# A change to a kernel

A Trainium2 kernel in raw Bass. Each change is traced through the code before it is run; then its result is given, and at the end why.

## The inputs

From the reference program:

~~~python
D_MODEL = 1024
BATCH = 1
SEQ = 256
DEPTH = 2
N_BRANCH = 4
HEAD_DIM = 64
BRANCH_WIDTH = D_MODEL // N_BRANCH
N_HEADS = BRANCH_WIDTH // HEAD_DIM
NORM_EPS = 1e-6
RW_DECAY_LORA = 64
RW_AAA_LORA = 64
RW_GATE_LORA = 128
RW_DECAY_SCALE = 0.606531
RW_LN_EPS = 64e-5
SB_BLOCK = 128
RET_CHUNK = 128
RET_GN_EPS = 1e-5
ROPE_BASE = 10000.0
CONV_WIDTH = 31
CONV_LN_EPS = 1e-5
D_FF = 2816
N_EXPERTS = 8
TOP_K = 2
D_FF_EXPERT = 1408
MOE_BLOCK = 256
RW_IN = 3 * BRANCH_WIDTH + RW_DECAY_LORA + RW_AAA_LORA + RW_GATE_LORA
SB_IN = 3 * BRANCH_WIDTH
RET_IN = 4 * BRANCH_WIDTH
CONV_IN = 2 * BRANCH_WIDTH
N_IN = RW_IN + SB_IN + RET_IN + CONV_IN
MIX_SPLITS = [RW_IN, RW_IN + SB_IN, RW_IN + SB_IN + RET_IN]
RW_SPLITS = [BRANCH_WIDTH, 2 * BRANCH_WIDTH, 3 * BRANCH_WIDTH,
             3 * BRANCH_WIDTH + RW_DECAY_LORA, 3 * BRANCH_WIDTH + RW_DECAY_LORA + RW_AAA_LORA]
N_A_LAYERS = DEPTH // 2
N_B_LAYERS = DEPTH - N_A_LAYERS
LRU_WIDTH = D_MODEL
LRU_HEADS = 8
def setup_inputs(seed=0):
    out = dict(first_inputs(seed))
    for name, value in second_inputs(seed + 1).items():
        if name != "x":
            out[name + "_2"] = value
    return out
def setup_inputs(seed=0):
    import zlib
    import numpy as np
    out = dict(_drawn_inputs(seed))
    spreads = {}
    factors = {'rw_k_k': 3.069,
     'rw_ln_b': 8.0,
     'conv_b': 4.878,
     'conv_ln_b': 8.0,
     'a_norm_2': 5.052,
     'a_gate_b_2': 8.0,
     'kv_norm_2': 8.0,
     'k_norm_2': 8.0,
     'cmp_pos_2': 28.139,
     'cmp_b1_2': 51.428,
     'cmp_b2_2': 37.368,
     'b_norm_2': 8.0,
     'b_gate_b_2': 64.0,
     'q_norm_2': 8.0,
     'f_norm_2': 3.169}
    for name, (base, spread) in spreads.items():
        noise = np.random.default_rng([zlib.crc32(name.encode()), seed]).standard_normal(out[name].shape)
        drawn = base * np.exp(spread * noise) if base else spread * noise
        out[name] = __import__('jax').numpy.asarray(drawn.astype(out[name].dtype))
    for name, factor in factors.items():
        out[name] = (out[name] * factor).astype(out[name].dtype)
    return out
~~~

## The kernel

This version passes the check below. Parts that the changes do not touch are left out, as marked.

~~~python
from contextlib import ExitStack
import numpy as np
import concourse.bass as bass
from concourse import mybir
F32 = mybir.dt.float32
F32R = mybir.dt.float32r
I32 = mybir.dt.int32
U32 = mybir.dt.uint32
ALU = mybir.AluOpType
ACT = mybir.ActivationFunctionType
AX = mybir.AxisListType.X
P = 128
T = 256
TT = T // P
D = 1024
KT = D // P
HD = 64
NH = 4
NHQ = 16
G = 4
# ... lines 21 to 33 left out
CB, CS = 32, 16
NC = (T - CB) // CS + 1
# ... lines 36 to 54 left out
def stages():
# ... lines 56 to 58 left out
    return [*mixers(0), ("dense", 2 * PART_UNITS, False), *mixers(1), ("moe", NE * PART_UNITS, False),
            ("lru_in", 8, False), ("lru_gate", 1, True), ("out2", NPROJ, True), ("f0", 2 * PART_UNITS, False),
            ("kv", 6, False), ("query_a", 2, False), ("cmp", 4, True), ("query_b", 2, False),
            ("out3", NPROJ, False), ("f1", 2 * PART_UNITS, False)]
WIDE_STAGES = ("dense", "moe", "f0", "f1")
WORK = 23336
class Units:
    def __init__(self):
        self.first, self.raw, self.cols, self.slot, self.high = {}, [], [], [], []
# ... lines 68 to 71 left out
        for name, count, raw in stages():
            self.first[name] = len(self.raw)
            for i in range(count):
# ... lines 75 to 85 left out
                slot = oldest(slot_user, slots)
                last = wide and i % PART_UNITS == PART_UNITS - 1 and FT % 2
                loads[slot] += 1
                self.raw.append(raw)
                self.cols.append(D if last else UNIT)
                self.slot.append(slot)
                self.slot_before.append(slot_user.get(slot))
                self.landing.append(16 * loads[slot])
                slot_user[slot] = g
# ... lines 95 to 104 left out
    def at(self, name, i=0):
        return self.first[name] + i
# ... lines 107 to 112 left out
    place, at = {}, 0
# ... lines 114 to 117 left out
CONSTS, N_CONSTS = columns([
    ("ident", P), ("rms_eps", 1), ("rw_eps", 1), ("ln_eps", 1), ("shift", 1), ("minus_shift", 1), ("one", 1),
    ("head_sum", P), ("head_mean", P), ("ones", P), ("strict", P), ("causal", P),
    ("suffix", P), ("levels", LEVELS * P), ("swap", P), ("cos", T), ("sin", T), ("cos_cmp", NC),
    ("sin_cmp", NC), ("decay", NH * T), ("not_before", P), ("causal_add", T + P), ("cmp_add", TT * NC),
    ("cmp_keep", TT * NC), ("experts", NE), ("slots", CAP)])
# ... lines 124 to 134 left out
def constant_arrays():
    c = np.zeros((P, N_CONSTS), np.float32)
    def put(name, a):
        at, n = CONSTS[name]
# ... lines 139 to 165 left out
    cmp_last = np.arange(NC) * CS + CB - 1
# ... lines 167 to 186 left out
def parameter_array(a):
    c = np.zeros((P, N_PARAMS), np.float32)
    def put(name, v, rows=slice(0, P)):
        at, n = PARAMS[name]
# ... lines 191 to 216 left out
    put("cmp_b2v", a["cmp_b2_2"][1][None, :], slice(0, 1))
# ... lines 218 to 222 left out
    put("gate_b", a["b_gate_b_2"][0][None, :], slice(0, 1))
# ... lines 224 to 227 left out
def weight_stream(a):
    units = []
# ... lines 230 to 255 left out
    for l in range(2):
# ... lines 257 to 261 left out
        for half in (BRANCH_ORDER[:2], BRANCH_ORDER[2:]):
            for b in half:
                narrow(a["w_gate"][l, b])
            for b in half:
                add(rows(a["w_branch"][l, b]))
        output(a["w_out"][l])
        if l == 0:
            for h in range(2):
                s = slice(h * FE, h * FE + FE)
# ... lines 271 to 274 left out
    def ffn(l):
        for h in range(2):
            s = slice(h * FE, h * FE + FE)
# ... lines 278 to 295 left out
        self.sem, self.names, self.count = sem, names, 0
    def at(self, name, rnd=0):
        return rnd * len(self.names) + self.names.index(name) + 1
    def mark(self, ins, name, rnd=0):
# ... lines 300 to 305 left out
        self.eng, self.sem, self.count = eng, sem, 0
# ... lines 307 to 315 left out
    def run(self, ins, steps=None, name=None, rnd=0):
        if steps is None:
            self.count += 1
            ins.then_inc(self.sem, 1)
            self.eng.wait_ge(self.sem, self.count)
        else:
            self.eng.wait_ge(steps.sem, steps.mark(ins, name, rnd))
def build(nc, stream, consts_in, params_in, x_in, out):
    units = Units()
    assert units.count == stream.shape[0]
    with ExitStack() as ctx:
# ... lines 327 to 359 left out
        with ExitStack() as shared:
            queries_at = 18944
            shared.enter_context(nc.sbuf_tensor("up_to_queries", [P, queries_at], F32))
# ... lines 363 to 365 left out
        banks = ctx.enter_context(nc.psum_tensor("banks", [P, 8, 512], F32))
# ... lines 367 to 369 left out
        def par(name, i=0, n=1, rows=slice(0, P)):
            at, _ = PARAMS[name]
            return params[rows, at + i:at + i + n]
        def w(at, *dims, rows=slice(0, P)):
            n = 1
            for d in dims:
                n *= d
            ap = work[rows, at:at + n]
            return ap if len(dims) == 1 else ap.rearrange(
                "p (a b) -> p a b" if len(dims) == 2 else "p (a b c) -> p a b c", **dict(zip("abc", dims)))
        def bank(b, n=1, rows=slice(0, P)):
            return banks[rows, b:b + n, :].rearrange("p a b -> p (a b)")
# ... lines 382 to 388 left out
        def half(r):
            return slice(HD * r, HD * r + HD)
# ... lines 391 to 417 left out
        chosen, slot, gate_of = (w(WORK - 96 + 32 * i, TT, 16) for i in range(3))
        KC, EXW, HIDN, KR, KD, VSW, QR, GA, KCM, VCM = 0, 2048, 3968, 4224, 6272, 8320, 9344, 11392, 11520, 11584
        HB, KSQ, QSQ = 12288, 14336, 16896
# ... lines 421 to 439 left out
        RW_A = Steps(sem("rw_scalar"), "lora", "sigmoids", "norm", "exps", "rows", *[f"T{n}" for n in range(1, LEVELS)],
# ... lines 441 to 452 left out
        merged_hi, merged_lo = sem("merged_hi"), sem("merged_lo")
# ... lines 454 to 475 left out
        KV_V = Steps(sem("kv_vector"), "windows", "k_squares", "k_normed", "k_rope", "cmp_squares", "cmp_normed",
                     "cmp_rope", "v_cmp")
        KV_P = Steps(sem("kv_products"), "k_mean", "k_rot", "k_cmp", "cmp_mean", "cmp_rot",
                     "v_cmp")
        KV_A = Steps(sem("kv_scalar"), "k_norm", "hidden0", "hidden1", "k_cmp", "k_copies", "cmp_norm")
        Q_P = Steps(sem("q_products"), "mean0", "rot0", "gates", "mean1", "rot1")
        Q_A = Steps(sem("q_scalar"), "input", "out0", "out1", "norm0", "out2", "out3", "gates", "norm1")
        Q_V = Steps(sem("q_vector"), "input", "input_lo", "squares0", "normed0", "rope0", "squares1", "normed1", "rope1")
        at_scores, at_turned, at_out = sem("at_scores"), sem("at_turned"), sem("at_out")
        at_masked, at_probs = sem("at_masked"), sem("at_probs")
        at_exps, at_copied = sem("at_exps"), sem("at_copied")
        CA_P = Steps(sem("cmp_at_products"), "scores")
        CA_V = Steps(sem("cmp_at_vector"), "shifted", "probs")
        CA_A = Steps(sem("cmp_at_scalar"), "exps")
        FIRST_EXPERT = {"dense": 0, "moe": 2, "f0": 2 + NE, "f1": 4 + NE}
        MOE_UNITS = PART_UNITS
        SPLIT = {"dense": 0, "f0": 1, "f1": 2}
        SPLIT_NORMS = (0, 1, 2, 4, 5, 6, 7)
        NORM_BANKS = {0: ((0, 1, 6, 7), (2, 3, 4, 5)), 2: ((0, 1, 6, 7), (2, 3, 4, 5)), 4: ((0, 1, 4, 5), (2, 3, 6, 7)),
                      1: ((0, 1, 4, 5), (2, 3, 6, 7)), 5: ((0, 1, 4, 5), (2, 3, 6, 7)), 7: ((0, 1, 4, 5), (2, 3, 6, 7))}
        def norm_tile(n, a, k):
            if n in NORM_BANKS:
                return bank(NORM_BANKS[n][a][k // 2])[:, (k % 2) * P:(k % 2) * P + P]
            return bank(2 * a + k // 4)[:, (k % 4) * P:(k % 4) * P + P]
        def input_part(n, a, q):
            return 8 * SPLIT_NORMS.index(n) + 4 * a + q + 1
        def ffn_tile_added(n, a, c):
            after = FIRST_EXPERT[{2: "moe", 4: "f0", 6: "f1"}[n]]
            return 4 * after + 1 - 4 + 2 * a + c + 1
# ... lines 505 to 511 stand in the diff
            return grid(bank(6)[:, 2 * P * (u % 2):2 * P * (u % 2) + 2 * P], 2)
        def at_part(part, u):
            g, a = u // TT, u % TT
            return part[:, 2 * g:2 * g + 2, a * P:a * P + P]
        def at_cmp_t(u):
            return w(19968 + 512 * (u % 2), 512, rows=slice(0, NC))
        CMP_S = 20992
        def ring_of(g):
            r = units.slot[g]
            return (ring[:, r, :] if r < RING_FIXED else more[:, r - RING_FIXED, :])[:, 0:units.cols[g]]
        def lo_of(g):
            r = units.slot[g]
            return (ring_lo[:, r, :] if r < RING_FIXED else more_lo[:, r - RING_FIXED, :])[:, 0:units.cols[g]]
        def hi_of(g):
            r = units.high[g]
            return (high[:, r, :] if r < HIGH_FIXED else more_high[:, r - HIGH_FIXED, :])[:, 0:units.cols[g]]
        def parts_of(g, at, n):
            return [v[:, at:at + n] for v in (hi_of(g), lo_of(g))]
        ATTENDED = 2 * 4
        block = ctx.enter_context(nc.Block())
        @block.sync
        def _(sp):
            for a in range(TT):
                sp.dma_start(x[:, a, :], x_in[0, a * P:a * P + P, :]).then_inc(x_loaded[a], 16)
            sp.dma_start(consts[:, 0:FIRST_CONSTS], consts_in[:, 0:FIRST_CONSTS]).then_inc(first_loaded, 16)
            sp.dma_start(params[:, 0:KT], params_in[:, 0:KT]).then_inc(first_loaded, 16)
            WORK_FREE = {units.at("dense"): (merged_lo, 4), units.at("moe"): (merged_lo, 8),
                         units.at("f0"): (LR_V.sem, LR_V.at("done1")),
                         units.at("f1"): (merged_lo, ATTENDED + 2 * G)}
            for l in range(2):
                WORK_FREE[units.at(f"out{l}")] = (RW_P.sem, RW_P.at("y", l))
            def load(g):
# ... lines 544 to 547 left out
                sp.dma_start(ring_of(g), stream[g, :, 0:units.cols[g]]).then_inc(landed[units.slot[g]], 16)
# ... lines 549 to 591 left out
        def _(act):
            chain = Chain(act, a_chain)
            run = chain.run
            def f(out_, in_, func, **kw):
                return act.activation(out_, in_, func, **kw)
# ... lines 597 to 627 left out
            def split(g):
                act.wait_ge(landed[units.slot[g]], units.landing[g])
                if units.high_before[g] is not None:
                    act.wait_ge(unit_used, units.high_before[g] + 1)
                f(hi_of(g), ring_of(g), ACT.Copy).then_inc(unit_hi, 1)
            def norm_after_ffn(n, gain, first):
                if n:
                    split(first)
                square(n, 0, 0)
                if n:
                    split(first + 1)
# ... lines 639 to 642 left out
                if n == 0:
                    split(first)
                norm_out(n, 1, gain)
                if n == 0:
                    split(first + 1)
                split(first + 2)
            def norm_after_project(n, gain, first=None):
                square(n, 0, 0)
                square(n, 0, 1)
                if first is not None:
                    split(first)
                    split(first + 1)
# ... lines 655 to 674 left out
            def rw_lora(l):
                act.wait_ge(RW_V.sem, RW_V.at("mixed", l))
                run(f(w(INV + 3584, T, rows=half(0)), w(MX + 6 * T, T, rows=half(0)), ACT.Tanh))
# ... lines 678 to 686 left out
            def rw_exps(l):
                act.wait_ge(RW_V.sem, RW_V.at("decays", l))
                run(f(w(PT, 512), w(INV + 2560, 512), ACT.Exp, bias=const("shift")))
                run(f(w(INV + 3072, 512), w(INV + 2048, 512), ACT.Exp, scale=-1.0, bias=const("minus_shift")))
                run(f(w(PT + 1536, 512), w(INV + 2048, 512), ACT.Exp, bias=const("shift")))
                run(f(small[:, 8:10], w(INV + 2048, 2, T)[:, :, P - 1], ACT.Exp), RW_A, "exps", l)
# ... lines 693 to 707 left out
            def side(l, name):
                if name[:-1] == "sb_scores":
# ... lines 710 to 714 left out
                    run(f(ln, ln, ACT.Exp, scale=-1.0))
                    run(f(ln, ln, ACT.Ln, bias=const("one")), SB_A, f"ln{r}", l)
                elif name[:-1] == "sb_suffix":
                    r = int(name[-1])
                    act.wait_ge(SB_V.sem, SB_V.at(f"logs{r}", l))
                    run(f(w(Z_AT[r], PAIR), w(Z_AT[r], PAIR), ACT.Exp), SB_A, f"weights{r}", l)
# ... lines 721 to 734 left out
            def mixers(l):
                first = units.at(f"win{l}")
                for q in range(4):
                    win(l, q)
                    split(first + q + 3)
                rw_lora(l)
                win(l, 4)
                split(first + 7)
                win(l, 5)
                run(f(w(PT + 20 * T, 512), w(PT + 20 * T, 512), ACT.Sigmoid), CV_A, "sigmoid", l)
                split(first + 8)
                rw_sigmoids(l)
                win(l, 6)
                split(first + 9)
                rw_exps(l)
                win(l, 7)
                split(first + 10)
                win(l, 8)
                split(first + 11)
                rw_rows(l)
                for q in range(9, NWIN):
                    win(l, q)
                    split(first + q + 3)
                    if q == 10:
                        sb_roots(l)
                for n in range(LEVELS):
# ... lines 761 to 765 left out
                    if n:
                        gate(l, n - 1)
                        if n + 2 < 8:
                            split(units.gate(l, n + 2))
# ... lines 770 to 774 left out
                split(units.gate(l, 8))
                rw_back(l, "u1")
                split(units.gate(l, 9))
                split(units.gate(l, 10))
                gate(l, 8)
                split(units.gate(l, 11))
                rw_dev(l)
                for n in range(9, 13):
                    gate(l, n)
                    split(units.gate(l, n + 3))
# ... lines 785 to 788 left out
                split(units.at(f"out{l}"))
# ... lines 790 to 792 left out
                split(out0 + 1)
                split(out0 + 2)
# ... lines 795 to 798 left out
                split(out0 + 3)
            def ffn_split(name):
                base = units.at(name)
                ready = [2]
                def split_to(u):
                    while ready[0] <= min(u, 2 * PART_UNITS - 1):
                        split(base + ready[0])
# ... lines 806 to 826 left out
            def moe_split(g):
                if g < NE * PART_UNITS:
                    split(units.at("moe") + g)
# ... lines 830 to 890 left out
            def lru():
                run(f(small[:, 16:24], par("a_lambda", 0, KT), ACT.Abs))
                run(f(small[:, 16:24], small[:, 16:24], ACT.Exp, scale=-1.0), LR_A, "lambda")
                first = units.at("lru_in")
                for q in range(8):
# ... lines 896 to 903 left out
                    if q < 5:
                        split(first + q + 3)
                act.wait_ge(LR_V.sem, LR_V.at("rate"))
                for i in range(2):
# ... lines 908 to 917 left out
                    for h in heads:
                        r = w(R_AT + h * T, T)
                        f(w(A_AT + h * T, T), r, ACT.Exp, scale=small[:, 48 + h:49 + h])
                        ins = f(w(TH_AT + h * T, T), r, ACT.Tanh, scale=small[:, 56 + h:57 + h])
                    run(ins, LR_A, f"exps{i}")
# ... lines 923 to 927 left out
            def keys_and_queries():
                first = units.at("kv")
                for n in range(6):
                    act.wait_ge(unit_used, first + n + 1)
                    if n < 2:
                        src = grid(banks[:, 4 + n, :], 2)
                        dst = w(KC + 1024 * n, G, T)
                        for r in range(2):
                            f(dst[0:HD, r::2, :], src[half(r), :, :], ACT.Copy)
                            ins = f(dst[HD:P, r::2, 0:T - 1], src[half(r), :, 1:T], ACT.Copy)
                    elif n < 4:
                        ins = f(w(KR + 512 * (n - 2), 512), banks[:, 4 + n, :], ACT.Copy)
                    else:
                        ins = f(w(VSW, TT, 512)[:, :, 256 * (n - 4):256 * (n - 4) + 256], grid(banks[:, n, :], 2), ACT.Copy)
                    chain.to(ins, kv_out, n + 1)
                    if n == 0:
                        act.wait_ge(Q_V.sem, Q_V.at("input"))
                        run(f(hb_hi[:, :, :], w(HB, KT, T), ACT.Copy), Q_A, "input")
                    if n < 5:
                        split(first + n + 3)
# ... lines 948 to 952 left out
                split(units.at("query_b"))
                query_norm(0)
                hidden_layer(1)
                split(units.at("query_b", 1))
                query(2)
                act.wait_ge(KV_P.sem, KV_P.at("k_cmp"))
                run(f(w(KCM, G * NC), bank(2)[:, 0:G * NC], ACT.Identity, bias=par("cmp_b2k")), KV_A, "k_cmp")
                act.wait_ge(KV_V.sem, KV_V.at("k_rope"))
                for b in range(2):
                    for d in range(2):
                        for r in range(2):
                            ins = f(w(KD + 1024 * b, G, T)[half(d), r::2, :], w(KR + 512 * b, 2, T)[half(r), :, :], ACT.Copy)
                run(ins, KV_A, "k_copies")
                query(3)
                act.wait_ge(KV_P.sem, KV_P.at("cmp_mean"))
                run(f(w(EXW, G * NC), bank(3)[:, 0:G * NC], ACT.Sqrt, bias=const("rms_eps")), KV_A, "cmp_norm")
                act.wait_ge(Q_P.sem, Q_P.at("gates"))
                run(f(w(GA, 96), bank(0)[:, 0:96], ACT.Sigmoid), Q_A, "gates")
                query_norm(1)
                for i in range(3):
                    split(units.at("out3", i))
            def hidden_layer(v):
                act.wait_ge(unit_used, units.at("cmp", 2 * v + 1) + 1)
                for m in range(2):
                    ins = f(w(HIDN + 128 * v + 64 * m, G * NC), bank(v)[:, 64 * m:64 * m + G * NC],
                            ACT.Gelu_apprx_tanh, bias=par("cmp_b1", 2 * v + m))
                run(ins, KV_A, f"hidden{v}")
            def query_unit(q):
                return units.at("query_a", q) if q < 2 else units.at("query_b", q - 2)
            def query(q):
                act.wait_ge(unit_used, query_unit(q) + 1)
                run(f(w(QR + 512 * q, 512), banks[:, Q_BANK[q], :], ACT.Copy), Q_A, f"out{q}")
            def query_norm(i):
                act.wait_ge(Q_P.sem, Q_P.at(f"mean{i}"))
                run(f(w(QSQ + 1024 * i, 1024), bank(Q_BANK[2 * i], 2), ACT.Sqrt, bias=const("rms_eps")), Q_A, f"norm{i}")
            def at_exp(k):
# ... lines 989 to 995 stand in the diff
                g, a, b = TASKS[k]
                act.wait_ge(at_turned, k + 1)
                if k >= 4:
                    act.wait_ge(at_out, k // 2 - 1)
                n = 4 * P * (a + 1)
                if b == 0:
                    f(at_cmp_t(k // 2), bank(7, rows=slice(0, NC)), ACT.Copy)
                f(at_t(k)[:, 0:n], bank(4, 2)[:, 0:n], ACT.Copy).then_inc(at_copied, 1)
            def at_store(u):
# ... lines 1005 to 1020 stand in the diff
                mixers(l)
                norm_after_project(2 * l + 1, f"norm_ffn{l}", None if l else units.at("dense"))
                if l == 0:
                    ffn_split("dense")
                else:
                    act.wait_ge(RT_V.sem, RT_V.at("gap"))
                    run(f(small[:, 4:6], small[:, 6:8], ACT.Exp), RT_A, "exp")
                    act.wait_ge(RT_V.sem, RT_V.at("flag"))
                    with act.If(act.value_load(crowded[0:1, 0:1], min_val=0, max_val=1) == 0):
                        experts_short()
                    with act.Else():
                        experts_crowded()
            norm_after_ffn(4, "a_norm", units.at("lru_in"))
            lru()
            norm_after_project(5, "f_norm0", units.at("f0"))
            ffn_split("f0")
            norm_after_ffn(6, "kv_norm", units.at("kv"))
            keys_and_queries()
            attention()
            norm_after_project(7, "f_norm1", units.at("f1"))
            ffn_split("f1")
        @block.tensor
        def _(pe):
            def mm(out_, lhsT, rhs, start=True, stop=True, **kw):
                return pe.matmul(out_, lhsT, rhs, start=start, stop=stop, **kw)
            def split_mm(out_, lhsT, rhs, start, stop):
                mm(out_, lhsT[0], rhs[0], start, False)
                mm(out_, lhsT[0], rhs[1], False, False)
                return mm(out_, lhsT[1], rhs[0], False, stop)
            INPUT = (h_hi, h_lo)
            LOWER = (hb_hi, hb_lo)
# ... lines 1052 to 1054 left out
            def raw_ready(g):
                pe.wait_ge(landed[units.slot[g]], units.landing[g])
# ... lines 1057 to 1111 left out
            def chunk(at, h, c):
                return w(at + (h // 2) * T + c * P, P, rows=half(h % 2))
            AT_, BT_, KT_, RT_ = PT, PT + 512, PT + 1024, PT + 1536
            def rw_lora(l):
                pe.wait_ge(RW_A.sem, RW_A.at("lora", l))
                for j in range(2):
                    mm(bank(0)[:, j * T:j * T + T], par(f"w2a2{l}", j * P, P, half(0)), w(INV + 3584, T, rows=half(0)))
                for j in range(2):
                    mm(bank(1)[:, j * T:j * T + T], par(f"w2a2{l}", j * P, P, half(1)), w(MX + 6 * T, T, rows=half(1)))
# ... lines 1121 to 1146 left out
            def block_products(n, b, lhs, rhs):
                for m in range(8):
# ... lines 1149 to 1152 left out
                    for r in range(P // side_):
                        at, rows = m * P + r * side_, slice(r * side_, r * side_ + side_)
# ... lines 1155 to 1175 left out
            def rw_w(l, c):
# ... lines 1177 to 1180 left out
                for h in range(NH):
# ... lines 1182 to 1184 left out
                    if c:
                        ins = mm(o, chunk(AT_, h, 1), w(MX + 768 + (h // 2) * HD, HD, rows=half(h % 2)),
# ... lines 1187 to 1194 left out
            def rw_state(l):
                pe.wait_ge(RW_A.sem, RW_A.at("u0", l))
                for h in range(NH):
                    o = bank(4, rows=half(h % 2))[:, (h // 2) * HD:(h // 2) * HD + HD]
# ... lines 1199 to 1202 left out
            def rw_y(l):
                pe.wait_ge(RW_A.sem, RW_A.at("u1", l))
                for h in range(NH):
                    for c in range(2):
                        o = bank(3, rows=half(h % 2))[:, (h // 2) * T + c * P:(h // 2) * T + c * P + P]
# ... lines 1208 to 1210 left out
                        if c:
                            ins = mm(o, w(MX + 768 + (h // 2) * HD, HD, rows=half(h % 2)), chunk(RT_, h, 1),
# ... lines 1213 to 1220 left out
            def scores(q, k, r):
                for t in range(2):
                    mm(bank(4)[:, t * T:t * T + T], w(k + t * T, P, rows=half(r)), w(q + t * T, T, rows=half(r)))
                for t in range(2):
                    ins = mm(bank(5)[:, t * P:t * P + P], w(k + t * T + P, P, rows=half(r)),
                             w(q + t * T + P, P, rows=half(r)))
                return ins
            def weighted(v0):
                for h in range(NH):
                    r, t = h % 2, h // 2
                    o = bank(4, rows=half(r))[:, t * T:t * T + T]
# ... lines 1232 to 1291 left out
                pe.wait_ge(RW_A.sem, RW_A.at("rows", l))
# ... lines 1293 to 1296 left out
            def sb_scales(l):
                pe.wait_ge(SB_V.sem, SB_V.at("scales", l))
                for i in range(8):
                    for r in range(2):
                        spread = sb_scale[:, 2 * i + r:2 * i + r + 1].to_broadcast([P, HD])
                        ins = mm(bank(4, 2, rows=half(r))[:, i * P:i * P + P], spread, const("ident"))
# ... lines 1303 to 1576 left out
            def hidden_layer(v):
# ... lines 1578 to 1582 left out
                for m in range(2):
                    for j in range(CB // 2):
                        ins = mm(bank(v)[:, 64 * m:64 * m + G * NC], raw_rows(first + j // 8, 8)[:, j % 8, m * P:m * P + P],
                                 w(EXW + 960 * v + j * G * NC, G * NC), j == 0, j == CB // 2 - 1)
# ... lines 1587 to 1603 left out
            def keys_and_queries():
# ... lines 1605 to 1625 left out
                for m in range(2):
                    ins = mm(bank(2)[:, 0:G * NC], par("cmp_w2k", m * P, P), w(HIDN + 64 * m, G * NC), m == 0, m == 1)
# ... lines 1628 to 1631 left out
                KV_P.mark(mm(bank(3)[:, 0:G * NC], const("head_mean"), w(EXW, G * NC)), "cmp_mean")
                for a in range(TT):
                    o = bank(0)[:, a * 48:a * 48 + 48]
                    for k in range(KT):
                        mm(o, w(HB, KT, T)[:, k, a * P:a * P + P], par("gate_w", k * 48, 48), k == 0, False)
                    at, _ = CONSTS["ones"]
                    ins = mm(o, consts[0:1, at:at + P], par("gate_b", 0, 48, slice(0, 1)), False, True)
# ... lines 1639 to 1641 left out
                KV_P.mark(mm(bank(2)[:, 0:G * NC], const("swap"), w(KCM, G * NC)), "cmp_rot")
                r = slice(0, NC)
                for g in range(G):
                    o = bank(3, rows=r)[:, g * HD:g * HD + HD]
                    for m in range(2):
                        mm(o, w(HIDN + 128 + 64 * m + g * NC, NC), par("cmp_w2v", m * HD, HD), m == 0, False)
                    at, _ = CONSTS["ones"]
                    ins = mm(o, consts[0:1, at:at + NC], par("cmp_b2v", 0, HD, slice(0, 1)), False, True)
# ... lines 1650 to 1655 left out
            def at_score(k):
                g, a, b = TASKS[k]
                n = P * (a + 1)
                if k >= 2:
                    pe.wait_ge(at_masked, k - 1)
                for t in range(2):
                    for r in range(2):
                        ins = mm(bank(2 * (k % 2) + r)[:, t * n:t * n + n],
                                 w(QR + (2 * g + t) * T + a * P, P, rows=half(r)),
                                 w(KD + 1024 * b + g * T, n, rows=half(r)))
                ins.then_inc(at_scores, 1)
            def at_turn(k):
                g, a, b = TASKS[k]
                n = P * (a + 1)
                if k:
                    pe.wait_ge(at_copied, k)
                else:
                    pe.wait_ge(CA_V.sem, CA_V.at("probs"))
                if b == 0:
                    for r in range(2):
                        for t in range(2):
                            i = 2 * r + t
                            pe.transpose(bank(7, rows=slice(0, NC))[:, i * P:i * P + P],
                                         w(CMP_S, 4, 8 * NC)[:, 2 * r + a, (2 * g + t) * NC:(2 * g + t) * NC + NC],
                                         const("ident"))
                pe.wait_ge(at_probs, k + 1)
                for i in range(4):
                    for c in range(a + 1):
                        ins = pe.transpose(bank(4, 2)[:, i * n + c * P:i * n + c * P + P],
                                           at_s(k)[:, i, c * P:c * P + P], const("ident"))
                ins.then_inc(at_turned, 1)
            def at_sum(u):
                g, a = u // TT, u % TT
                n = P * (a + 1)
# ... lines 1690 to 1719 stand in the diff
                def merged_ready(k):
                    if k % 2 == 0:
                        pe.wait_ge(merged_lo, 4 * l + k // 2 + 1)
                project(l, merged_ready)
                if l == 0:
                    ffn_split("dense", 1)
                else:
                    pe.wait_ge(hT_first, TT)
                    pe.wait_ge(hT_second, TT)
                    for a in range(TT):
                        for k in range(KT):
                            ins = mm(bank(0)[:, a * NE:a * NE + NE], hT[:, k, a * P:a * P + P],
                                     par("router", k * NE, NE), k == 0, k == KT - 1)
                    RT_P.mark(ins, "logits")
                    pe.wait_ge(RT_V.sem, RT_V.at("chosen"))
                    for a in range(TT):
                        mm(bank(1)[:, a * NE:a * NE + NE], const("strict"), chosen[:, a, 0:NE], True, a == 0)
                        if a:
                            mm(bank(1)[:, a * NE:a * NE + NE], const("ones"), chosen[:, 0, 0:NE], False, True)
                    for a in range(TT):
                        ins = mm(bank(1)[:, 2 * NE:3 * NE], const("ones"), chosen[:, a, 0:NE], a == 0, a == 1)
                    RT_P.mark(ins, "slots")
                    pe.wait_ge(RT_V.sem, RT_V.at("flag"))
                    with pe.If(pe.value_load(crowded[0:1, 0:1], min_val=0, max_val=1) == 0):
                        experts_short()
                    with pe.Else():
                        experts_crowded()
            norm_after_ffn(4)
            lru()
# ... lines 1749 to 1752 left out
            def attended(k):
                if k == 0:
                    pe.wait_ge(merged_lo, ATTENDED + 2 * G)
# ... lines 1756 to 1758 left out
        def _(dve):
# ... lines 1760 to 1767 left out
            def low(g):
                dve.wait_ge(unit_hi, units.splits[g])
                tt(lo_of(g), ring_of(g), hi_of(g).bitcast(F32), SUB).then_inc(unit_lo, 1)
# ... lines 1771 to 1866 left out
            def rw_operands(l):
# ... lines 1868 to 1879 left out
                for j in range(4):
                    s = slice(j * P, j * P + P)
# ... lines 1882 to 1887 left out
                for j in range(2):
                    s = slice(j * T, j * T + T)
# ... lines 1890 to 1892 left out
                dve.wait_ge(RW_A.sem, RW_A.at("exps", l))
# ... lines 1894 to 1897 left out
                for j in range(2):
                    s = slice(j * T, j * T + T)
# ... lines 1900 to 1957 left out
            def rw_done(l):
                y = w(RW_Y[0], 512)
                over_dev(RW_A, *RW_Y, l)
                for j in range(2):
                    s = slice(j * T, j * T + T)
# ... lines 1963 to 2079 left out
            def merged_low(l, q):
                dve.wait_ge(merged_hi, 4 * l + q + 1)
                tt(m_lo[:, 2 * q:2 * q + 2, :], w(MERGED + 512 * q, 2, T), m_hi[:, 2 * q:2 * q + 2, :].bitcast(F32),
                   SUB).then_inc(merged_lo, 1)
# ... lines 2084 to 2157 left out
            def route():
# ... lines 2159 to 2187 left out
                run(dve.tensor_copy(slot[:, :, 0:NE], grid(bank(1)[:, 0:2 * NE], 2)))
                run(dve.tensor_reduce(small[:, 12:13], bank(1)[:, 2 * NE:3 * NE], AX, MAX))
                run(ts(crowded[:, :], small[:, 12:13], float(CAP), None, ALU.is_gt), RT_V, "flag")
            def moe_select(e):
# ... lines 2192 to 2195 left out
                for a in range(TT):
                    ins = ts(sel[:, a, :], const("slots"), slot[:, a, e:e + 1], chosen[:, a, e:e + 1], ALU.is_equal, MUL)
# ... lines 2198 to 2291 left out
            def lru():
# ... lines 2293 to 2327 left out
                for i in range(2):
# ... lines 2329 to 2332 left out
                    dve.wait_ge(LR_A.sem, LR_A.at(f"exps{i}"))
# ... lines 2334 to 2337 left out
                    for h in range(KT // 2):
                        s_ = slice(h * T, h * T + T)
# ... lines 2340 to 2355 left out
            def keys_and_queries():
                kv0 = units.at("kv")
                for i in range(2 * TT):
                    a, ks = i // 2, slice(4 * (i % 2), 4 * (i % 2) + 4)
                    g = par("b_norm", 4 * (i % 2), 4).unsqueeze(2).to_broadcast([P, 4, P])
                    ins = tt(w(HB, KT, T)[:, ks, a * P:a * P + P], grid(bank(i), 4), g, MUL)
# ... lines 2362 to 2364 left out
                run(tt(hb_lo[:, :, :], w(HB, KT, T), hb_hi[:, :, :].bitcast(F32), SUB), Q_V, "input_lo")
                low(kv0 + 4)
                dve.wait_ge(kv_out, 2)
                for v in range(2):
                    src = w(KC + 1024 * v, G, T).rearrange("p g (n s) -> p s g n", s=CS)
                    for j in range(2):
                        pos = par("cmp_pos", 16 * v + 8 * j, 8).unsqueeze(2).unsqueeze(3).to_broadcast([P, 8, G, NC])
                        ins = tt(w(EXW + 960 * v + 480 * j, 8, G, NC), src[:, 0::2, :, j:j + NC], pos, ADD)
# ... lines 2373 to 2386 left out
                dve.wait_ge(KV_P.sem, KV_P.at("k_rot"))
                rotate(w(KR, 4, T), grid(bank(2, 2), 4), const("cos"), const("sin"), w(KSQ, 4, T), 4,
                       KV_V, "k_rope")
                low(units.at("query_b"))
                query_norm(0)
                low(units.at("query_b", 1))
                dve.wait_ge(KV_A.sem, KV_A.at("k_cmp"))
                k, sq = w(KCM, G * NC), w(EXW, G * NC)
                run(tt(sq, k, k, MUL), KV_V, "cmp_squares")
                query_rope(0)
                query_squares(1)
                dve.wait_ge(KV_A.sem, KV_A.at("cmp_norm"))
                run(dve.reciprocal(sq, sq))
                run(stt(k, k, par("k_norm", 0), sq, MUL, MUL), KV_V, "cmp_normed")
                query_norm(1)
                dve.wait_ge(KV_P.sem, KV_P.at("cmp_rot"))
                rotate(w(KCM, G, NC), grid(bank(2)[:, 0:G * NC], G), const("cos_cmp"), const("sin_cmp"),
                       w(EXW, G, NC), G, KV_V, "cmp_rope")
                dve.wait_ge(KV_P.sem, KV_P.at("v_cmp"))
                r = slice(0, NC)
                run(dve.tensor_copy(w(VCM, G * HD, rows=r), bank(3, rows=r)[:, 0:G * HD]), KV_V, "v_cmp")
                query_rope(1)
                for i in range(3):
                    low(units.at("out3", i))
            def at_low(u):
                dve.wait_ge(merged_hi, ATTENDED + u + 1)
                tt(at_part(m_lo, u), at_result(u), at_part(m_hi, u).bitcast(F32), SUB).then_inc(merged_lo, 1)
            def at_mask(k):
                g, a, b = TASKS[k]
                n = P * (a + 1)
# ... lines 2417 to 2434 stand in the diff
                ga = w(GA + 48 * a, 3, 16)[:, b + 1, 4 * g:4 * g + 4].rearrange("p (t r) -> p r t", t=2)
                run(tt(grid(wt, 2), grid(wt, 2), ga, MUL))
                s = at_s(k)
                tt(s, s, wt.unsqueeze(2).to_broadcast([P, 4, P * (a + 1)]), MUL).then_inc(at_probs, 1)
            def cmp_mask():
                dve.wait_ge(CA_P.sem, CA_P.at("scores"))
                for r in range(2):
                    for a in range(TT):
                        src = grid(bank(4 + r)[:, 8 * a * NC:8 * (a + 1) * NC], 8)
                        mask = bc(grid(const("cmp_add"), 2)[:, a, :], 8)
                        ins = stt(w(CMP_S + 240 * r + 120 * a, 8, NC), src, HD ** -0.5, mask, MUL, ADD)
                run(ins)
                s = w(CMP_S, 32, NC)
                run(dve.tensor_reduce(small[:, 64:96], s, AX, MAX))
                run(tt(s, s, small[:, 64:96].unsqueeze(2).to_broadcast([P, 32, NC]), SUB), CA_V, "shifted")
            def cmp_norm():
                dve.wait_ge(CA_A.sem, CA_A.at("exps"))
                s, wt = w(CMP_S, 32, NC), small[:, 96:128]
                run(dve.tensor_reduce(wt, s, AX, ADD))
                run(dve.reciprocal(wt, wt))
                for r in range(2):
                    wr = grid(wt, 2)[:, r, :]
                    ga = w(GA, 2, 3, 16)[:, :, 0, :].rearrange("p a (j r) -> p a j r", r=2)[:, :, :, r]
                    ins = tt(grid(wr, 2), grid(wr, 2), ga, MUL)
                run(ins)
                for r in range(2):
                    for a in range(TT):
                        sr = w(CMP_S + 240 * r + 120 * a, 8, NC)
                        ins = tt(sr, sr, bc(grid(const("cmp_keep"), 2)[:, a, :], 8), MUL)
                run(ins)
# ... lines 2465 to 2481 stand in the diff
                mixers(l)
                project_and_norm(l, f"norm_ffn{l}", None if l else units.at("dense"))
                if l == 0:
                    ffn_split("dense", 2, units.at("win1"))
                else:
                    route()
                    with dve.If(dve.value_load(crowded[0:1, 0:1], min_val=0, max_val=1) == 0):
                        experts_short()
                    with dve.Else():
                        experts_crowded()
            norm_after_ffn(4, "a_norm", units.at("lru_in"))
            lru()
            project_and_norm(2, "f_norm0", units.at("f0"))
            ffn_split("f0", 6, units.at("kv"))
            norm_after_ffn(6, "kv_norm", units.at("kv"))
            keys_and_queries()
            attention()
            project_and_norm(3, "f_norm1", units.at("f1"))
            ffn_split("f1")
def kernel(**inputs):
    import concourse.bacc as bacc
    from concourse.bass_utils import run_bass_kernel_spmd
    a = {name: np.asarray(v) for name, v in inputs.items()}
    arrays = {"weights_in": weight_stream(a), "consts_in": constant_arrays(), "params_in": parameter_array(a),
              "x_in": np.ascontiguousarray(a["x"])}
    nc = bacc.Bacc("TRN2", target_bir_lowering=False, num_devices=1)
    aps = [nc.dram_tensor(name, v.shape, F32, kind="ExternalInput").ap() for name, v in arrays.items()]
    out = nc.dram_tensor("out", (1, T, D), F32, kind="ExternalOutput").ap()
    build(nc, *aps, out)
    return run_bass_kernel_spmd(nc, [arrays], core_ids=[0]).results[0]["out"]
~~~

## The check

Each version is built for the chip and then run in the instruction-level simulator with its race detector on. The run must end, and the outputs must be finite and agree with the reference within bounds. A version can fail by a data race, a semaphore race, a deadlock, NaN or inf, wrong values, a read of memory that it has not written, or a refusal by the build. The simulator fills memory that was never written with NaN and refuses most reads of bytes that still belong to an earlier tile.

## Change 1, to the kernel above

~~~diff
--- before.py
+++ after.py
@@ -505,7 +505,7 @@
         N_PARTS = {"dense": 2, "moe": NE, "f0": 2, "f1": 2}
         TASKS = [(g, a, b) for g in range(G) for a in range(TT) for b in range(2)]
         def at_s(k):
-            return w((HB, HB + 1024, queries_at)[k % 3], 4, P * (TASKS[k][1] + 1))
+            return w((HB, HB + 1024, queries_at, queries_at + 2560)[k % 4], 4, P * (TASKS[k][1] + 1))
         def at_t(k):
             return w(1024 * (k % 4), 1024)
         def at_result(u):
@@ -989,7 +989,7 @@
                 act.wait_ge(at_masked, k + 1)
                 for h in range(4):
                     s = at_s(k)[:, h, :]
-                    c = 4 * (k % 3) + h
+                    c = 4 * (k % 4) + h
                     ins = f(s, s, ACT.Exp, bias=small[:, 32 + c:33 + c], accum_out=small[:, 48 + c:49 + c])
                 ins.then_inc(at_exps, 1)
             def at_copy(k):
@@ -1005,16 +1005,18 @@
                 act.wait_ge(at_out, u + 1)
                 f(at_part(m_hi, u), at_result(u), ACT.Copy).then_inc(merged_hi, 1)
             def attention():
-                at_exp(0)
-                act.wait_ge(CA_V.sem, CA_V.at("shifted"))
-                run(f(w(CMP_S, 480), w(CMP_S, 480), ACT.Exp), CA_A, "exps")
-                for k in range(len(TASKS)):
-                    if k + 1 < len(TASKS):
-                        at_exp(k + 1)
-                    at_copy(k)
-                    if k % 2 == 0 and k:
-                        at_store(k // 2 - 1)
-                split(units.at("out3", 3))
+                for slot in range(len(TASKS) + 4):
+                    if slot < len(TASKS):
+                        at_exp(slot)
+                    if slot == 0:
+                        act.wait_ge(CA_V.sem, CA_V.at("shifted"))
+                        run(f(w(CMP_S, 480), w(CMP_S, 480), ACT.Exp), CA_A, "exps")
+                    if slot % 2 and slot >= 5:
+                        at_store((slot - 5) // 2)
+                    if 0 <= slot - 2 < len(TASKS):
+                        at_copy(slot - 2)
+                    if slot == len(TASKS):
+                        split(units.at("out3", 3))
                 at_store(2 * G - 1)
             for l in range(2):
                 norm_after_ffn(2 * l, f"norm_mix{l}", units.at(f"win{l}"))
@@ -1690,30 +1692,34 @@
                 pe.wait_ge(at_copied, 2 * u + 2)
                 if u >= 2:
                     pe.wait_ge(merged_lo, ATTENDED + u - 1)
-                for i in range(4):
-                    o = bank(6, rows=half(i // 2))[:, (2 * (u % 2) + i % 2) * P:(2 * (u % 2) + i % 2) * P + P]
-                    mm(o, w(VCM + g * HD, HD, rows=slice(0, NC)), at_cmp_t(u)[:, i * P:i * P + P], True, False)
+                for t in range(2):
+                    o = [bank(6, rows=half(r))[:, (2 * (u % 2) + t) * P:(2 * (u % 2) + t) * P + P] for r in range(2)]
+                    for r in range(2):
+                        mm(o[r], w(VCM + g * HD, HD, rows=slice(0, NC)),
+                           at_cmp_t(u)[:, (2 * r + t) * P:(2 * r + t) * P + P], True, False)
                     for b in range(2):
                         for c in range(a + 1):
-                            ins = mm(o, w(VSW + 512 * c + 256 * b + g * HD, HD),
-                                     at_t(2 * u + b)[:, i * n + c * P:i * n + c * P + P], False, b == 1 and c == a)
+                            for r in range(2):
+                                at = (2 * r + t) * n + c * P
+                                ins = mm(o[r], w(VSW + 512 * c + 256 * b + g * HD, HD), at_t(2 * u + b)[:, at:at + P],
+                                         False, b == 1 and c == a)
                 ins.then_inc(at_out, 1)
             def attention():
+                at_score(0)
+                at_score(1)
                 for a in range(TT):
                     for j in range(KT):
                         for r in range(2):
                             ins = mm(bank(4 + r)[:, (8 * a + j) * NC:(8 * a + j) * NC + NC],
                                      w(QR + j * T + a * P, P, rows=half(r)), w(KCM + (j // 2) * NC, NC, rows=half(r)))
                 CA_P.mark(ins, "scores")
-                at_score(0)
-                at_score(1)
-                for k in range(len(TASKS)):
-                    if k + 2 < len(TASKS):
-                        at_score(k + 2)
-                    at_turn(k)
-                    if k % 2 == 0 and k:
-                        at_sum(k // 2 - 1)
-                at_sum(2 * G - 1)
+                for slot in range(len(TASKS) + 4):
+                    if 0 <= slot - 2 < len(TASKS):
+                        at_turn(slot - 2)
+                    if slot + 2 < len(TASKS):
+                        at_score(slot + 2)
+                    if slot % 2 == 0 and slot >= 4:
+                        at_sum(slot // 2 - 2)
             for l in range(2):
                 norm_after_ffn(2 * l)
                 mixers(l)
@@ -2417,18 +2423,18 @@
                 at, _ = CONSTS["causal_add"]
                 mask = consts[:, at + (1 - a) * P:at + 2 * P]
                 dve.wait_ge(at_scores, k + 1)
-                if k >= 3:
-                    dve.wait_ge(at_turned, k - 2)
+                if k >= 4:
+                    dve.wait_ge(at_turned, k - 3)
                 s = at_s(k)
                 for r in range(2):
                     ins = stt(s[:, 2 * r:2 * r + 2, :], grid(bank(2 * (k % 2) + r)[:, 0:2 * n], 2), HD ** -0.5,
                               bc(mask, 2), MUL, ADD)
                 run(ins)
-                c = 4 * (k % 3)
+                c = 4 * (k % 4)
                 dve.tensor_reduce(small[:, 32 + c:36 + c], s, AX, MAX, negate=True).then_inc(at_masked, 1)
             def at_norm(k):
                 g, a, b = TASKS[k]
-                c = 4 * (k % 3)
+                c = 4 * (k % 4)
                 dve.wait_ge(at_exps, k + 1)
                 wt = small[:, 48 + c:52 + c]
                 run(dve.reciprocal(wt, wt))
@@ -2465,17 +2471,19 @@
                 run(tt(s, s, wt.unsqueeze(2).to_broadcast([P, 32, NC]), MUL), CA_V, "probs")
             def attention():
                 at_mask(0)
-                cmp_mask()
-                at_mask(1)
-                cmp_norm()
-                for k in range(len(TASKS)):
-                    if k:
-                        if k + 1 < len(TASKS):
-                            at_mask(k + 1)
-                    at_norm(k)
-                    if k % 2 == 0 and k:
-                        at_low(k // 2 - 1)
-                low(units.at("out3", 3))
+                for slot in range(len(TASKS) + 4):
+                    if slot + 1 < len(TASKS):
+                        at_mask(slot + 1)
+                    if slot == 0:
+                        cmp_mask()
+                    if 0 <= slot - 1 < len(TASKS):
+                        at_norm(slot - 1)
+                    if slot == 1:
+                        cmp_norm()
+                    if slot % 2 and slot >= 5:
+                        at_low((slot - 5) // 2)
+                    if slot == len(TASKS):
+                        low(units.at("out3", 3))
                 at_low(2 * G - 1)
             for l in range(2):
                 norm_after_ffn(2 * l, f"norm_mix{l}", units.at(f"win{l}"))
~~~

### Trace

1. The hunks, in order.
   - `at_s`: three score buffers become four; the new one is at `queries_at + 2560`, indexed `k % 4`.
   - `at_exp`: `c = 4 * (k % 4) + h`, columns of `small`.
   - ACT `attention`: a loop of `len(TASKS) + 4` slots around `at_exp`, `at_store`, `at_copy`, the `split`, and the kept `at_store(2 * G - 1)`. Touches `merged_hi`, `m_hi`, bank 6.
   - PE `at_sum`: the two partition halves of bank 6 are interleaved. PE `attention`: scores 0 and 1 before the compressed scores, then a slot loop with no final `at_sum`.
   - DVE `at_mask` and `at_norm`: `k % 4` columns, and the wait becomes `at_turned, k - 3` for k >= 4.
   - DVE `attention`: a slot loop, with the kept `at_low(2 * G - 1)`. Touches `merged_lo`, `m_lo`, bank 6.

2. Does the fourth buffer fit? `queries_at` is 18944, so it starts at 21504 and is at most 4 * 256 = 1024 long, ending at 22528. The third buffer is 18944 to 19968. `at_cmp_t` covers 19968 to 20992. `CMP_S` covers 20992 to 21472. The routing tiles start at `WORK - 96` = 23240. No overlap among these. `WORK_FREE` holds the load of `f1` until `merged_lo` reaches `ATTENDED + 2 * G` = 16. What else aliases this region is partly in left-out lines.

3. Columns of `small`: c is 0, 4, 8 or 12, so maxima occupy 32 to 47 and sums 48 to 63. `cmp_mask` uses 64 to 95 and `cmp_norm` 96 to 127. Disjoint.

4. Reuse of a buffer: `at_mask(4)` waits `at_turned` >= 1, which is `at_turn(0)`, the last reader of buffer 0. In general `at_mask(k)` waits for k - 3 turns, that is `at_turn(k - 4)`. The turn itself waits `at_probs, k + 1`, so the norm that used the same sum columns is also finished. Closed by `dve.wait_ge(at_turned, k - 3)`.

5. Can the three slot loops deadlock? `TASKS` has 4 * 2 * 2 = 16 entries, so slots run 0 to 19.
   - Slot 0: DVE does mask 1 (needs score 1, issued before the loop) and `cmp_mask`; ACT does exp 0 and the compressed exps; PE issues score 2 after mask 0.
   - Slot 1: DVE does mask 2, norm 0, `cmp_norm`; PE issues score 3 after mask 1.
   - Slot 2: PE does turn 0 (needs `probs` and norm 0, both DVE slot 1), then score 4; DVE does mask 3 and norm 1; ACT does exp 2 and copy 0.
   - Slot 3: DVE mask 4 needs turn 0 and score 4, both PE slot 2.
   - Middle, slot 10: PE turn 8 needs copy 7 (ACT slot 9) and norm 8 (DVE slot 9). Sum 3 needs `at_copied` 8, which is copy 7, and `merged_lo` 8 + 2 = 10, which is low 1 (DVE slot 7). ACT copy 8 needs `at_out` >= 3, sum 2, PE slot 8.
   - Store u is at ACT slot 2u + 5 and needs sum u at PE slot 2u + 4. Every wait points to an earlier slot, or to the same slot on an engine not waiting back. No cycle.

6. Transposed buffers: `at_t` has four slots. Copy k, k >= 4, waits `at_out` >= k // 2 - 1, which is the sum that read `at_t(k - 4)`. `at_cmp_t` alternates under the same wait. Banks 4, 5 and 7 are rewritten by turn k only after `at_copied, k`. Turn 0 waits for `probs`, which is after `cmp_mask` read banks 4 and 5. Closed.

7. Does moving scores 0 and 1 ahead of the compressed scores lose a wait? The removed and added blocks print no wait between them on PE, so both orders stand behind the same earlier waits. The operands of the scores, `QR` and `KD`, are written by ACT and DVE in `keys_and_queries`; the end of PE's part is left out, so its waits are not judged.

8. Do the interleaved groups in bank 6 spoil each other? The r = 0 output is on partitions 0 to 63 and r = 1 on 64 to 127. The Trainium skill's page on PSUM states that `first_mm` clears bits per bank and 32-partition quadrant, and that groups in different quadrants are independent. The groups of t = 0 are closed before t = 1 starts. The final matmul is r = 1, and the TensorE completes matmuls in program order, so the single increment of `at_out` covers r = 0. Sound.

9. Last trips of PE: `if slot % 2 == 0 and slot >= 4: at_sum(slot // 2 - 2)` gives slots 4, 6, ..., 18, hence u = 0 to 7. Eight sums, each once; `at_out` ends at 8. The removed final `at_sum` is covered.

10. Last trips of ACT: `if slot % 2 and slot >= 5: at_store((slot - 5) // 2)` gives slots 5, 7, ..., 19, hence u = 0 to 7. Slot 19 is in `range(20)` and gives (19 - 5) // 2 = 7. The kept line after the loop, `at_store(2 * G - 1)`, is again `at_store(7)`. So the last store is issued twice. DVE has the same shape: slot 19 gives `at_low(7)`, and `at_low(2 * G - 1)` repeats it.

11. Is the repetition harmless because the values are equal? The first `at_store(7)` writes `at_part(m_hi, 7)` and brings `merged_hi` from 15 to 16, given eight increments from the mixers. DVE's `dve.wait_ge(merged_hi, ATTENDED + u + 1)` is 16, so the first `at_low(7)` may begin then, reading `at_part(m_hi, 7)`. ACT's second `at_store(7)` waits only `at_out` >= 8, already met, and writes the same bytes. Nothing orders ACT's second write with DVE's read: an unordered write and read in SBUF. Both also read bank 6 at once, and the PSUM page counts reads against reads as a collision.

12. The consumer has the same hole. `attended(0)` waits `merged_lo` >= `ATTENDED + 2 * G` = 16, which the first `at_low(7)` meets. The second `at_low(7)` then writes `at_part(m_lo, 7)` while the PE may read it in the projection. DVE's second low waits only for 16 on `merged_hi`, so no wait ties it to the PE, nor to ACT's second store, which raises the count to 17.

13. Could another outcome come first? Every wait is still met, so the repetition causes no hang. Values written twice are the same, so wrong numbers are unlikely in the simulator. Increments of each semaphore come from one engine in queue order, so a semaphore race is less direct.

14. Weighing: the slot schedule, the four buffers and the interleaved sums hold as far as printed. The certain fault is the doubled last store and low: the second ACT write of `m_hi` against DVE's read, then the second DVE write of `m_lo` against the PE's reads. These are unordered on every schedule, so the race detector should stop the run with a data race.

Verdict before the run: it fails with a data race (chance of passing: 6 in 100).

### Result

The version failed with a data race.

~~~text
PsumBankConflict: PSUM bank conflict (core 0): PE WRITE(banks) and the earlier DVE READ(banks) both use PSUM bank 6, partitions 0-31, and nothing orders them: the earlier instruction is DVE instruction #1222 and engine PE is only synchronized with DVE instructions through #1221.
Prior Instruction I-21809 : DVE TensorTensor wait:S[merged_hi]>=9 out=[dt.float32r@m_lo_set:[[2048, 128], [256, 2], [1, 128]]] in=[dt.float32@banks_set+3072:[[4096, 128], [1, 256]], dt.float32@m_hi_set:[[2048, 128], [256, 2], [1, 128]]] op=AluOpType.subtract  update:S[merged_lo]++1
Current Instruction I-17172 :  PE Matmult wait:S[at_copied]>=4 out=[dt.float32@banks_set+3328:[[4096, 64], [1, 128]]] in=[dt.float32@work_set+20480:[[23336, 15], [1, 128]], dt.float32@work_set+11584:[[23336, 15], [1, 64]]] start_tensor_calc=True stop_tensor_calc=False tile_size=(32, 64) tile_position=(0, 0) 
~~~

## Trying a fix

The DVE read waits `merged_hi` >= 9 and starts at `banks` 3072: `at_low(0)`. The PE matmul waits `at_copied` >= 4 and writes from 3328: the opening matmul of `at_sum(1)`, in the other columns of bank 6. Disjoint columns still collide. `at_sum` waits for `merged_lo` only from u = 2, and then for `at_low(u - 2)`. Before the change, `at_low(0)` preceded `at_norm(3)`, whose turn preceded `at_sum(1)`. Now `if slot % 2 and slot >= 5:` puts it after `at_norm(4)`, the last DVE work that `at_turn(4)` waits for. A repair must order `at_sum(u)` after `at_low(u - 1)`, count `ATTENDED + u`; a wait in `at_sum` states that whatever the slot order. The kept final `at_store` and `at_low` repeat slot 19 and race separately, so both go.

~~~diff
--- before.py
+++ after.py
@@ -1018,5 +1018,4 @@
                     if slot == len(TASKS):
                         split(units.at("out3", 3))
-                at_store(2 * G - 1)
             for l in range(2):
                 norm_after_ffn(2 * l, f"norm_mix{l}", units.at(f"win{l}"))
@@ -1691,6 +1690,6 @@
                 n = P * (a + 1)
                 pe.wait_ge(at_copied, 2 * u + 2)
-                if u >= 2:
-                    pe.wait_ge(merged_lo, ATTENDED + u - 1)
+                if u:
+                    pe.wait_ge(merged_lo, ATTENDED + u)
                 for t in range(2):
                     o = [bank(6, rows=half(r))[:, (2 * (u % 2) + t) * P:(2 * (u % 2) + t) * P + P] for r in range(2)]
@@ -2485,5 +2484,4 @@
                     if slot == len(TASKS):
                         low(units.at("out3", 3))
-                at_low(2 * G - 1)
             for l in range(2):
                 norm_after_ffn(2 * l, f"norm_mix{l}", units.at(f"win{l}"))
~~~

`at_sum(u)` in PE slot 2u + 4 now waits for `at_low(u - 1)` in DVE slot 2u + 3, which needs the store in ACT slot 2u + 3 and the sum in PE slot 2u + 2. No cycle follows. `at_store(u + 1)` also falls behind `at_low(u)` through `at_out`. Eight stores and eight lows bring both counts to exactly 16. The remaining risk is an alias of the fourth buffer in left-out lines. Chance of passing: 88 in 100.

The patched version passed the check.

The pass confirms the three edits together; the patched version was not run on a chip. The new wait cures the reported conflict: each `at_sum` after the first follows the previous unit's DVE read of bank 6. The overlap of those two that it removes is the fault itself; the slot loops, four buffers and interleaved sums stay. No run tested the removal of the repeated store and low alone, so that race is argued from the printed lines, not proven.

## Why change 1 failed

The Trainium skill's PSUM page keeps engines apart by bank and 32-partition quadrant, not by address: such a collision, on disjoint columns too, raises an error on trn2 and may return wrong data, so a chip is exposed too. Before the change the missing wait was covered for every unit after the first: `at_low(u - 1)` preceded `at_norm(2u + 1)` on DVE, and through `at_probs` the PE passed that norm before `at_sum(u)`.

The trace in hindsight. The outcome was reached by a wrong cause: steps 10 to 12 blamed the doubled last store and low. The run stopped at units 0 and 1, long before unit 7.

Step 14 is false where it says that "the slot schedule" holds "as far as printed"; the new slot order removed the ordering between `at_low(u - 1)` and `at_sum(u)`. Step 5 computed that sum 3 waits for low 1, but tested this only for deadlock; the bank needs low 2. Step 8 looked at bank 6 only among PE groups.

By the printed lines the doubled `at_store(7)` and `at_low(7)` are a real second hazard, which no run showed; the patched version removes both. Steps 2 and 7 left doubts resting on left-out lines, which the patched version's result closes for the simulator.

To carry over. When a change reorders slots on several engines, recheck each PSUM bank shared by alternating column halves: where the quadrants are the same, a write must be ordered after the previous unit's reads on every other engine, by its own wait or through a chain of others, and a chain that once gave that order may be gone.
